# Transformer layers with top-2 mixture-of-experts routing over 256 tokens

A Trainium2 kernel in Tile, and a series of changes to it. Each change is traced through the code, then its result is given.

The kernel runs mixing, cross-attention, a 32-expert layer and further attention layers on 256 tokens held in `x`. In the expert layer, expert 0 is computed for all tokens, and experts 1 to 31 run in 16 `UNITS`: `select`, `take` and `put` gather up to 32 tokens per expert into `xs2`, `up` and `down` stream weight chunks of 256 rows by 512 columns, and `scatter`, or `add` for the last two units, adds the result to `x`; `overflow` handles tokens past the 32nd slot. `nextraw` hands a weight load the next buffer from the chain `raws`, and a chunk is multiplied either as high and low parts or, if native, directly in float32. `stream` calls `tick` after each chunk, and `at` schedules the gathers, PSUM reads and scatters by tick between the matmuls. Tile derives waits from the order in which the code emits accesses and gives each tag its `bufs` slots; `keep` wraps an instruction in `tc.keep_in_program_order`.

## The kernel

This version passes the check below. Parts that the changes do not touch are left out, as marked.

~~~python
import collections
import functools
import itertools
import math
from contextlib import ExitStack
import numpy as np
import concourse.bass as bass
import concourse.tile as tile
from concourse import mybir
from concourse._compat import with_exitstack
F32 = mybir.dt.float32
F32R = mybir.dt.float32r
I32 = mybir.dt.int32
AF = mybir.ActivationFunctionType
ALU = mybir.AluOpType
AX = mybir.AxisListType
P = 128
T = 256
NT = T // P
D = 1024
KD = D // P
KC = 2
RAW = 4
MOE_RAW = 15
LAG = 3
PAST = 12
E0_DOWN = 44
E0_FIRST = 3
OVER = 11
GAINS = 8
ADDS = 3
ADDX = (2, 5, 3, 7)
NATIVE = (3, 11)
NATIVE_FROM = 3
NATIVE_TO = 13
NATIVE_END = ()
EPS = 1e-6
NEG = -1e30
BUCKET_FROM = [16, 19, 21, 24, 27, 31, 35, 40, 46, 52, 59, 67, 77, 87, 99, 113]
def _bucket(d):
    return d if d < 16 else 16 + sum(d >= b for b in BUCKET_FROM) - 1
def make_consts():
    i = np.arange(P)
    s, c = i[:, None], i[None, :]
    f = np.float32
    cols = {}
    cols["ident"] = (s == c).astype(f)
    cols["tri16"] = ((s <= c) & (s // 64 == c // 64)).astype(f) / f(16.0)
    cols["nlincl"] = -(s >= c).astype(f)
    cols["nones"] = -np.ones((P, P), f)
    cols["ones"] = np.ones((P, P), f)
    cols["before"] = (s < c).astype(f)
    cols["kltq"] = (s < c).astype(f)
# ... lines 54 to 56 left out
    cols["comb"] = ((s // 64 == e) & (s % 32 == r)).astype(f)
    cols["slots"] = np.broadcast_to(np.arange(32, dtype=f) - f(1000), (P, 32))
    cols["index"] = i.astype(f)[:, None]
    cols["down_from"] = np.broadcast_to(64 - np.arange(32, dtype=f), (P, 32))
    cols["order"] = np.broadcast_to(np.arange(32, dtype=f), (P, 32))
    oh = np.zeros((P, 384), f)
    for j in range(384):
        if j <= 255:
            oh[_bucket(255 - j), j] = 1.0
        else:
            oh[32, j] = NEG
    cols["bucket"] = oh
# ... lines 69 to 75 left out
    where, at = {}, 0
    for k in sum(GROUPS, ()):
        where[k] = (at, cols[k].shape[1])
        at += cols[k].shape[1]
    table = np.ascontiguousarray(np.concatenate([cols[k] for k in where], 1).astype(f))
    return table, where
GROUPS = (("ident", "ones", "before", "comb", "slots", "index", "down_from", "order"), ("tri16", "bucket"),
          ("cos", "sin", "cneg", "kltq", "nlincl", "nones"))
CONSTS, WHERE = make_consts()
@with_exitstack
def forward(ctx: ExitStack, tc: tile.TileContext, a: dict, out: bass.AP, dbg=None, upto=99):
    nc = tc.nc
    mm = nc.tensor.matmul
    const = ctx.enter_context(tc.tile_pool(name="const", bufs=1))
    big = ctx.enter_context(tc.tile_pool(name="big", bufs=1))
    wraw = ctx.enter_context(tc.tile_pool(name="wraw", bufs=RAW))
    whi = ctx.enter_context(tc.tile_pool(name="whi", bufs=4))
    wlo = ctx.enter_context(tc.tile_pool(name="wlo", bufs=4))
    tmp = ctx.enter_context(tc.tile_pool(name="tmp", bufs=2))
    gbp = ctx.enter_context(tc.tile_pool(name="gbp", bufs=1))
    sml = ctx.enter_context(tc.tile_pool(name="sml", bufs=3))
    psm = ctx.enter_context(tc.tile_pool(name="psm", bufs=4, space=bass.MemoryType.PSUM))
    pst = ctx.enter_context(tc.tile_pool(name="pst", bufs=2, space=bass.MemoryType.PSUM))
    psa = ctx.enter_context(tc.tile_pool(name="psa", bufs=2, space=bass.MemoryType.PSUM))
    dram = ctx.enter_context(tc.tile_pool(name="dram", bufs=1, space=bass.MemoryType.DRAM))
    def new(pool, shape, dt=F32, name="t", **kw):
        return pool.tile(shape, dt, name=name, tag=name, **kw)
    def bcast_rows(ap, n=P):
        return bass.AP(tensor=ap.tensor, offset=ap.offset, ap=[[0, n]] + [list(x) for x in ap.ap])
    x = new(big, [P, NT, D], name="x")
    ctab = {}
    def constants(pool, names, eng):
        first, end = WHERE[names[0]][0], sum(WHERE[names[-1]])
        v = new(pool, [P, end - first], name="c_" + names[0])
        eng.dma_start(out=v, in_=a["consts"][:, first:end])
        for k in names:
            ctab[k] = v[:, WHERE[k][0] - first:sum(WHERE[k]) - first]
# ... lines 113 to 119 left out
    def rstd_of(ss, n, dim, name):
        v = new(sml, [P, 8], name="v_" + name)
        nc.vector.tensor_scalar(v[:, :n], ss, 1.0 / dim, EPS, op0=ALU.mult, op1=ALU.add)
        r = new(sml, [P, 8], name="r_" + name)
        nc.gpsimd.tensor_tensor(r[:, :n], v[:, :n], mhalf[:, :n], op=ALU.pow)
        return r
    def gain(ap, pool=gbp, eng=nc.sync):
        g = new(pool, [P, D], name="gain")
        eng.dma_start(out=g, in_=bcast_rows(ap))
        return g
    def split(pool, shape, name):
        return new(pool, shape, F32R, name=name + "h"), new(pool, shape, F32R, name=name + "l")
    def free(ins):
        return ins
    def transpose_split(src, hi, lo, t, nk, scale=None, order=free):
# ... lines 135 to 141 left out
        else:
            nc.scalar.activation(h, ps[:, :nk], AF.Copy, scale=scale)
            nc.vector.scalar_tensor_tensor(l, ps[:, :nk], scale, h.bitcast(F32), op0=ALU.mult, op1=ALU.subtract)
    def new_h(pool=big, pre="h"):
        return [split(pool, [P, 4, T], pre + n) for n in "AB"]
    def slices(*halves):
        return [(h[0][:, k], h[1][:, k]) for h in halves for k in range(h[0].shape[1])]
    class Norm:
        def __init__(self, g, pool=big, pre="h"):
            self.g, self.h = g, new_h(pool, pre)
            self.ss = new(sml, [P, 2, NT], name="ss" + pre)
        def feed(self, src, t, half, order=free):
            hs = slice(half * 512, half * 512 + 512)
            xg = new(tmp, [P, 512], name="xg")
            order(nc.vector.tensor_mul(xg, src, self.g[:, hs]))
            transpose_split(xg, *self.h[half], t, 4, order=order)
            sq = new(tmp, [P, 512], name="sq", bufs=1)
            order(nc.scalar.activation(sq, src, AF.Square, accum_out=self.ss[:, half, t:t + 1]))
        def done(self):
            s2 = new(sml, [P, NT], name="s2")
            nc.vector.tensor_add(s2, self.ss[:, 0], self.ss[:, 1])
            self.r = rstd_of(s2, NT, D, "n")
            self.xs = slices(*self.h)
            return self
        def scale(self, t):
            return self.r[:, t:t + 1]
    def norm_rows(src, g, out):
        ss = new(sml, [P, 1], name="ss")
        nc.scalar.activation(out, src, AF.Square, accum_out=ss)
        r = rstd_of(ss, 1, D, "n")
        nc.vector.scalar_tensor_tensor(out, src, r[:, 0:1], g, op0=ALU.mult, op1=ALU.mult)
    def scaled(dst, src, r, eng):
        if eng == "s":
            nc.scalar.activation(dst, src, AF.Copy, scale=r)
        else:
            nc.vector.tensor_scalar(dst, src, r, None, op0=ALU.mult)
    def keep(ins):
        return tc.keep_in_program_order(ins)
    def chunk(pool, tag, kc, n, dt=F32):
        v = new(pool, [P, KC, 512], dt, name=tag, **({"bufs": 2} if tag == "Y" else {}))
        return v if n == 512 else v.rearrange("p k n -> p (k n)")[:, 0:kc * n].rearrange("p (k n) -> p k n", n=n)
    def load(parts, kc, n, pool=wraw, tag="raw"):
        raw = chunk(pool, tag, kc, n)
        at = 0
        for src in parts:
            w = src.shape[1]
            nc.sync.dma_start(out=raw[:, :kc, at:at + w], in_=src.rearrange("(k p) n -> p k n", p=P))
            at += w
        return raw
    def high(raw, kc, n, order=free):
        h = chunk(whi, "wh", kc, n, F32R)
        order(nc.scalar.activation(h[:, :kc], raw[:, :kc], AF.Copy))
        return h
    def low(raw, h, kc, n, order=free):
        l = chunk(wlo, "wl", kc, n, F32R)
        order(nc.vector.tensor_sub(l[:, :kc], raw[:, :kc], h[:, :kc].bitcast(F32)))
        return l
    def halves(raw, kc, n, *order):
        h = high(raw, kc, n, *order)
        return h, low(raw, h, kc, n, *order)
    def wload(parts, kc, n):
        return halves(load(parts, kc, n), kc, n)
# ... lines 204 to 208 left out
        def go(t, k0, kc, wh, wl):
            for i, (part, ww) in enumerate(((0, wh), (1, wh), (0, wl))):
                for k in range(kc):
                    mm(ps[t][:, :n], xs[k0 + k][part][:, t * P:(t + 1) * P], ww[:, k, :n],
                       start=(k0 == 0 and i == 0 and k == 0), stop=(k0 + kc == nk and i == 2 and k == kc - 1))
# ... lines 214 to 225 left out
    def add_to_x(xs, W, then=None):
        for half in range(2):
            hs = slice(half * 512, (half + 1) * 512)
            def evac(t, ps):
                nc.vector.tensor_add(x[:, t, hs], x[:, t, hs], ps)
                if then:
                    then(x[:, t, hs], t, half)
            dense(xs, [W[:, hs]], 512, evac, tail=3 if half else 1)
    def dump(name, ap):
        if dbg is not None and name in dbg:
            nc.sync.dma_start(out=dbg[name], in_=ap)
# ... lines 237 to 245 left out
    mp = mix.enter_context(tc.tile_pool(name="mixp", bufs=1))
# ... lines 247 to 307 left out
    bdram = dram.tile([8, 384], F32, name="bdram")
    nc.gpsimd.dma_start(out=bdram, in_=brow)
    rdram = dram.tile([P, 8 * 384], F32, name="rdram")
# ... lines 311 to 336 left out
    def rows_into(dst, nrm):
        return lambda t, ps: scaled(dst[:, t], ps, nrm.scale(t), "sv"[t])
# ... lines 339 to 359 left out
    def rows_T(dst, nrm, scale=1.0):
        def evac(t, pp):
            qm = new(tmp, [P, 512], name="rows")
            scaled(qm, pp, nrm.scale(t), "vs"[t])
            ps = new(pst, [P, 4, P], name="tp")
            for k in range(4):
                nc.tensor.transpose(ps[:, k, :], qm[:, k * P:(k + 1) * P], ident)
            nc.scalar.activation(dst[:, :, t * P:(t + 1) * P], ps, AF.Copy, scale=scale)
        return evac
# ... lines 369 to 398 left out
    def softmax_scores(h, ps, qT, kT, rows, j):
        mm(ps[:, 0:256], qT[rows, j, P:2 * P], kT[rows, j, 0:256], start=True, stop=True)
        mm(ps[:, 256:384], qT[rows, j, 0:P], kT[rows, j, 0:P], start=True, stop=True)
# ... lines 402 to 412 left out
    def transpose_probs(p, pool):
        ps = new(pst, [P, 512], name="tp")
        for b in range(3):
            nc.tensor.transpose(ps[:, b * P:(b + 1) * P], p[:, b * P:(b + 1) * P], ident)
        pT = new(pool, [P, 3, P], name="pT", bufs=2)
        nc.any.tensor_copy(pT, ps[:, 0:384].rearrange("p (b q) -> p b q", b=3))
        return pT
# ... lines 420 to 442 left out
    def gates(nrm, zg, W, base, bias=None):
        for i in range(4):
            def evac(t, ps):
                dst = zg[:, i // 2, t, (i % 2) * 512:(i % 2) * 512 + 512]
                if bias is None:
                    scaled(dst, ps, nrm.scale(t), "s")
                else:
                    nc.vector.scalar_tensor_tensor(dst, ps, nrm.scale(t), bias[:, i * 512:(i + 1) * 512], op0=ALU.mult, op1=ALU.add)
            dense(nrm.xs, [W[:, base + 512 * i:base + 512 * (i + 1)]], 512, evac)
    def gate_tanh(zg):
        for i in range(2):
            nc.scalar.activation(zg[:, i], zg[:, i], AF.Tanh, scale=0.5)
# ... lines 455 to 457 left out
            def evac(t, ps):
                nc.vector.scalar_tensor_tensor(zg[:, 0, t, hs], zg[:, 0, t, hs], 1.0, ps, op0=ALU.add, op1=ALU.mult)
# ... lines 460 to 465 left out
            def evac(t, ps):
                nc.vector.scalar_tensor_tensor(zg[:, 1, t, hs], zg[:, 1, t, hs], 1.0, ps, op0=ALU.add, op1=ALU.mult)
                nc.vector.tensor_add(zg[:, 0, t, hs], zg[:, 0, t, hs], zg[:, 1, t, hs])
                transpose_split(zg[:, 0, t, hs], *m, t, 4, scale=0.5)
# ... lines 470 to 486 left out
    rowp = rawstack.enter_context(tc.tile_pool(name="rowp", bufs=1, reuse_waits="tile"))
    moeraw = rawstack.enter_context(tc.tile_pool(name="moeraw", bufs=MOE_RAW, reuse_waits="tile"))
    def finish():
        for t in range(NT):
            nc.sync.dma_start(out=out[0, t * P:(t + 1) * P, :], in_=x[:, t])
    if upto <= 1:
        return finish()
    with tc.tile_pool(name="crossp", bufs=1, reuse_waits="tile") as cp:
# ... lines 495 to 513 left out
        for h in range(4):
            p = pm[h]
            pt = new(pst, [P, NT, T], name="tp")
            for b in range(2):
                for t in range(NT):
                    nc.tensor.transpose(pt[:, b, t * P:(t + 1) * P], p[:, t, b * P:(b + 1) * P], ident)
            pT = new(cp, [P, NT, T], name="pTc", bufs=2)
            nc.any.tensor_copy(pT, pt)
            po = new(psa, [P, 512], name="at")
            for b in range(2):
                mm(po[:, 0:T], vc[:, b, h * P:(h + 1) * P], pT[:, b], start=(b == 0), stop=(b == 1))
            nc.scalar.activation(oT[0][:, h], po[:, 0:T], AF.Copy)
            nc.vector.tensor_sub(oT[1][:, h], po[:, 0:T], oT[0][:, h].bitcast(F32))
        gmoe = gain(a["g_moe"][0])
        xgm = new(cp, [P, NT, D], name="xgm")
        ssm = new(sml, [P, 2, NT], name="ssm")
        hTf = [new(big, [P, 4, T], F32R, name=n).bitcast(F32) for n in ("hAh", "hBh")]
        pl = []
        def logits(t, half):
            for k in range(4 * half, 4 * half + 4):
                keep(mm(pl[t][:, 0:36], hTf[half][:, k % 4, t * P:(t + 1) * P], wr[:, k], start=(k == 0), stop=(k == KD - 1)))
        def feed_moe(src, t, half):
            hs = slice(half * 512, half * 512 + 512)
            if half and t == 0:
                pl.extend(new(psm, [P, 512], name="mm") for _ in range(NT))
                for i in range(NT):
                    logits(i, 0)
            nc.vector.tensor_mul(xgm[:, t, hs], src, gmoe[:, hs])
            ps = new(pst, [P, 4, P], name="tp")
            for k in range(4):
                keep(nc.tensor.transpose(ps[:, k, :], xgm[:, t, half * 512 + k * P:half * 512 + (k + 1) * P], ident))
            sq = new(tmp, [P, 512], name="sq", bufs=1)
            nc.scalar.activation(sq, src, AF.Square, accum_out=ssm[:, half, t:t + 1])
            nc.scalar.copy(hTf[half][:, :, t * P:(t + 1) * P], ps)
            if half and t:
                logits(0, 1)
        xr = new(rowp, [P, NT, D], name="xr")
        wr = new(rowp, [P, KD, 36], name="wr")
        nc.gpsimd.dma_start(out=wr[:, :, 0:4], in_=a["w_router_group"][0].rearrange("(k p) n -> p k n", p=P))
# ... lines 553 to 558 left out
        nc.vector.tensor_add(ss, ssm[:, 0], ssm[:, 1])
        rm = rstd_of(ss, NT, D, "m")
        logits(1, 1)
        lg = new(rowp, [P, NT, 36], name="lg")
        for t in range(NT):
            nc.vector.scalar_tensor_tensor(lg[:, t], pl[t][:, 0:36], rm[:, t:t + 1], rb, op0=ALU.mult, op1=ALU.add)
        for t in range(NT):
            keep(nc.scalar.activation(xr[:, t], xgm[:, t], AF.Copy, scale=rm[:, t:t + 1]))
    if upto <= 2:
        return finish()
    moe = ExitStack()
    mp = moe.enter_context(tc.tile_pool(name="moep", bufs=1, reuse_waits="tile"))
    mp2 = moe.enter_context(tc.tile_pool(name="moep2", bufs=1, reuse_waits="tile"))
    shared = [(big, "hAl"), (big, "hAh"), (big, "hBh")] + [(wraw, "raw")] * RAW
    free = [(moeraw, "raw")] * MOE_RAW + [(big, n) for n in ("kTc", "vc", "hBl")] + [(gbp, "gain")]
    raws = itertools.chain(shared[3:] + free + shared[:1], [(mp, "Y")] * 2, shared[3:] + free + shared[:1], itertools.cycle(shared[3:] + free + shared[:3]))
    closing = []
    def nextraw():
        return next(v for v in raws if not closing or v[0] is not big or v[1] in ("kTc", "vc"))
    wg, wu, wd = a["w_exp_gate"][0], a["w_exp_up"][0], a["w_exp_down"][0]
    def product(lhs, W, nk):
        acc = [new(psa, [P, 512], name="at") for _ in range(NT)]
        for k0 in range(0, nk, KC):
            raw = load([W[k0 * P:(k0 + KC) * P, :]], KC, 512, *nextraw())
            for t in range(NT):
                for k in range(KC):
                    keep(mm(acc[t], lhs(k0 + k, t), raw[:, k], start=(k0 + k == 0), stop=(k0 + k == nk - 1)))
                yield
        return acc
    e0 = []
    def expert0():
        def rows(k, t):
            return hTf[k // 4][:, k % 4, t * P:(t + 1) * P]
        acc = yield from product(rows, wg[0], KD)
        yield
        h0 = new(mp, [P, NT, 512], name="Y", bufs=2)
        for t in range(NT):
# ... lines 596 to 603 left out
        for t in range(NT):
            ps = new(pst, [P, 4, P], name="tp")
            for k in range(4):
                keep(nc.tensor.transpose(ps[:, k, :], h0[:, t, k * P:(k + 1) * P], ident))
            keep(nc.scalar.copy(hT0[:, :, t * P:(t + 1) * P], ps))
        e0.append(hT0)
    def expert0_down():
        hT0 = e0[0]
        for half in range(2):
            hs = slice(half * 512, (half + 1) * 512)
            acc = yield from product(lambda k, t: hT0[:, k, t * P:(t + 1) * P], wd[0, :, hs], 4)
            for t in range(NT):
                keep(nc.vector.scalar_tensor_tensor(x[:, t, hs], acc[t], wt[:, t, 0:1], x[:, t, hs], op0=ALU.mult, op1=ALU.add))
    side = expert0()
    for _ in range(E0_FIRST):
        next(side)
    def s3(name, n):
        return new(mp, [P, NT, n], name=name)
    def b3(v, n):
        return v.to_broadcast([P, NT, n])
    counting = new(rowp, [P, 2, P], F32R, name="counting")
    before, ones = counting[:, 0], counting[:, 1]
    nc.gpsimd.tensor_copy(before, cst("before"))
    nc.gpsimd.tensor_copy(ones, cst("ones"))
    def each(v):
        return v.rearrange("p t (g o) -> p t g o", o=1).to_broadcast([P, NT, 4, 8])
    def by_group(v):
        return v.rearrange("p t (g e) -> p t g e", g=4)
    tt, stt = nc.vector.tensor_tensor, nc.vector.scalar_tensor_tensor
    order, down_from = cst("order"), cst("down_from")
    def first_max(v, n, name, op=ALU.is_equal):
        m, at, mi, oh = s3("m" + name, 1), s3("at" + name, n), s3("mi" + name, 1), s3("oh" + name, n)
        nc.vector.tensor_reduce(m, v, axis=AX.X, op=ALU.max)
        for t in range(NT):
            stt(at[:, t], v[:, t], m[:, t], down_from[:, 0:n], op0=ALU.is_equal, op1=ALU.mult)
        nc.vector.tensor_reduce(mi, at, axis=AX.X, op=ALU.max)
        keep(tt(oh, at, b3(mi, n), op=op))
        return m, oh
    gm, others = first_max(lg[:, :, 0:4], 4, "g", ALU.not_equal)
    em = s3("em", 32)
    stt(by_group(em), each(others), NEG, by_group(lg[:, :, 4:36]), op0=ALU.mult, op1=ALU.add)
    m1, oh1 = first_max(em, 32, "a")
    em2 = s3("em2", 32)
    stt(em2, oh1, -3e38, em, op0=ALU.mult, op1=ALU.add)
    m2, oh2 = first_max(em2, 32, "b")
    am = new(mp, [P, NT, 32], F32R, name="am")
    keep(tt(am, oh1, oh2, op=ALU.add))
    pk = new(psm, [P, NT, 32], name="mm")
    keep(mm(pk[:, 0], before, am[:, 0], start=True, stop=True))
    keep(mm(pk[:, 1], before, am[:, 1], start=True, stop=False))
    keep(mm(pk[:, 1], ones, am[:, 0], start=False, stop=True))
    key = s3("key", 32)
    keep(stt(key, am.bitcast(F32), -1000.0, pk, op0=ALU.mult, op1=ALU.add))
    xs2 = [new(mp, [P, KD, 3, 2, 32], F32R, name="xs%d" % i) for i in range(2)]
    hs2 = []
    for v in xs2:
        nc.gpsimd.memset(v[:, :, 1].bitcast(F32), 0.0)
    comb = cst("comb")
    slots = cst("slots")
    sels, Yg, sT = {}, {}, {}
    UNITS = [(1 + 2 * u, 2 + 2 * u) for u in range(7)] + [(15,)] + [(2 * u, 2 * u + 1) for u in range(8, 16)]
    last = len(UNITS) - 1
    agenda, clock = collections.defaultdict(list), [0]
    def at(n, fn, *args):
        if n <= 0:
            fn(*args)
        else:
            agenda[clock[0] + n].append((fn, args))
    def tick():
        clock[0] += 1
        for fn, args in agenda.pop(clock[0], ()):
            fn(*args)
    def flush():
        while agenda:
            tick()
    def select(u):
        n = sum(len(v) for v in UNITS[u:u + 2])
        e0 = UNITS[u][0]
        sel = sels[u] = new(mp2, [P, NT, 4, 32], name="sel")
        if n < 4:
            nc.gpsimd.memset(sel[:, :, n:], 0.0)
        keep(tt(sel[:, :, 0:n], key[:, :, e0:e0 + n].rearrange("p t (e o) -> p t e o", o=1).to_broadcast([P, NT, n, 32]),
                slots[:, None, None, :].to_broadcast([P, NT, n, 32]), op=ALU.is_equal))
    def take(u, k0):
        ps = new(pst, [P, 4, 2, 2, 32], name="tp")
        for k in range(4):
            for t in range(NT):
                keep(mm(ps[:, k].rearrange("p u e r -> p (u e r)"), xr[:, t, (k0 + k) * P:(k0 + k + 1) * P],
                        sels[u][:, t].rearrange("p e r -> p (e r)"), start=(t == 0), stop=(t == NT - 1)))
        return ps
    def put(k0, ps, units=(0, 1)):
        views = [(xs2[i][:, k0:k0 + 4, 0::2], ps[:, :, i]) for i in units]
        for v, src in views:
            keep(nc.scalar.copy(v[:, :, :, 0], src))
        for v, src in views:
            keep(tt(v[:, :, :, 1], src, v[:, :, :, 0].bitcast(F32), op=ALU.subtract))
    def gather(u, first, step, lag):
        select(u)
        for i in range(2):
            at(first + step * i, lambda k0: at(lag, put, k0, take(u, k0)), 4 * i)
    wt = s3("wt", 32)
    def shares():
        ge, gs, pg, e2, den = s3("ge", 4), s3("gs", 1), s3("pg", 1), s3("e2", 1), s3("den", 1)
        keep(tt(ge, lg[:, :, 0:4], b3(gm, 4), op=ALU.subtract))
        keep(tt(e2, m2, m1, op=ALU.subtract))
        keep(nc.scalar.activation(ge, ge, AF.Exp))
        keep(nc.scalar.activation(e2, e2, AF.Exp))
        yield
        keep(nc.vector.tensor_reduce(gs, ge, axis=AX.X, op=ALU.add))
        keep(nc.vector.tensor_scalar(den, e2, 1.0, None, op0=ALU.add))
        yield
        keep(nc.vector.reciprocal(pg, gs))
        keep(nc.vector.reciprocal(den, den))
        yield
        keep(tt(den, den, pg, op=ALU.mult))
        yield
        keep(tt(e2, e2, den, op=ALU.mult))
        keep(tt(wt, oh1, b3(den, 32), op=ALU.mult))
        yield
        keep(tt(oh2, oh2, b3(e2, 32), op=ALU.mult))
        yield
        keep(tt(wt, wt, oh2, op=ALU.add))
    ids = new(mp, [1, 17], I32, name="ids")
    wodram = dram.tile([16, T], F32, name="wodram")
    iddram = dram.tile([17], I32, name="iddram")
    def past_slots():
        wo = s3("wo", 32)
        keep(stt(wo, key, -968.0, wt, op0=ALU.is_ge, op1=ALU.mult))
        pc = new(pst, [P, 512], name="tp")
        pw = pc[:, 256:512]
        for t in range(NT):
            keep(nc.tensor.transpose(pw[0:32, t * P:(t + 1) * P], wo[:, t], ident))
        for t in range(NT):
            keep(mm(pc[0:32, 0:1], am.bitcast(F32)[:, t], cst("ones")[:, 0:1], start=(t == 0), stop=(t == NT - 1)))
        yield
        fl = new(mp, [32, 1], name="fl")
        keep(nc.vector.tensor_scalar(fl, pc[0:32, 0:1], 32.5, None, op0=ALU.is_ge))
        keep(nc.vector.memset(fl[0:1], 0.0))
        woT = new(tmp, [P, 512], name="xg")[0:32, 0:T]
        keep(nc.vector.tensor_copy(woT, pw[0:32, 0:T]))
        keep(mm(pc[0:32, 1:2], cst("before")[0:32, 0:32], fl, start=True, stop=True))
        yield
        pos = new(mp, [32, 1], name="pos")
        keep(nc.vector.tensor_copy(pos, pc[0:32, 1:2]))
        pick = new(mp, [32, 16], name="pick")
        keep(nc.vector.tensor_scalar(pick, order[0:32, 0:16], pos, fl, op0=ALU.is_equal, op1=ALU.mult))
        keep(mm(pc[0:1, 16:32], cst("index")[0:32], pick, start=True, stop=True))
        keep(mm(pc[0:1, 32:33], fl, cst("ones")[0:32, 0:1], start=True, stop=True))
        keep(mm(pw[0:16], pick, woT, start=True, stop=True))
        yield
        keep(nc.vector.tensor_copy(ids, pc[0:1, 16:33]))
        wos = new(tmp, [P, 512], name="xg")[0:16, 0:T]
        keep(nc.vector.tensor_copy(wos, pw[0:16]))
        nc.gpsimd.dma_start(out=wodram, in_=wos)
        nc.gpsimd.dma_start(out=iddram.rearrange("(o n) -> o n", o=1), in_=ids)
    def parts(xf, e, nk, last, acc, W, col):
        def go(k0, *ww):
            for w in ww:
                for k in range(KC):
                    lhs = xf[:, k0 + k, e * 64:e * 64 + P]
                    keep(mm(acc, lhs.bitcast(F32) if len(ww) == 1 else lhs, w[:, k],
                            start=(e == 0 and k0 == 0 and w is ww[0] and k == 0),
                            stop=(e == last and k0 + KC == nk and w is ww[-1] and k == KC - 1)))
        return [(W[k0 * P:(k0 + KC) * P, col:col + 512], functools.partial(go, k0)) for k0 in range(0, nk, KC)]
    ahead, ready = collections.deque(), collections.deque()
    def stream(chunks, unit, native=NATIVE):
        for i, (src, go) in enumerate(chunks):
            if ready:
                go(*ready.popleft())
            else:
                raw = ahead.popleft() if ahead else load([src], KC, 512, *nextraw())
                go(*([raw] if i in native and NATIVE_FROM <= unit <= NATIVE_TO else halves(raw, KC, 512, keep)))
            tick()
    def flat(v):
        return v.rearrange("p k a b c -> p k (a b c)")
    def weights(u):
        ex = UNITS[u]
        n = len(ex)
        sel = sels[u - u % 2][:, :, u % 2 * 2:u % 2 * 2 + 2]
        selw = new(mp2, [P, NT, 2, 2, 32], name="selw")
        if n < 2:
            nc.gpsimd.memset(selw, 0.0)
        for d in range(2):
            nc.gpsimd.tensor_tensor(selw[:, :, 0:n, d], sel[:, :, 0:n],
                                    wt[:, :, ex[0]:ex[0] + n].rearrange("p t (e o) -> p t e o", o=1).to_broadcast([P, NT, n, 32]),
                                    op=ALU.mult)
        ps = new(psm, [P, 512], name="mm")
        def turn():
            for t in range(NT):
                nc.tensor.transpose(ps[:, t * P:(t + 1) * P], selw[:, t].rearrange("p e d r -> p (e d r)"), ident)
            at(LAG, read)
        def read():
            sT[u] = new(mp, [P, T], name="selT", bufs=4)
            keep(nc.scalar.copy(sT[u], ps[:, 0:T]))
        at(2, turn)
    def up_chunks(u, G=None, U=None):
        return [c for e, x_ in enumerate(UNITS[u]) for acc, W in ((G, wg), (U, wu))
                for c in parts(flat(xs2[u % 2]), e, KD, len(UNITS[u]) - 1, acc, W[x_], 0)]
    def up(u):
        G, U = new(psm, [P, 512], name="mm"), new(psm, [P, 512], name="mm")
        at(2 if u else PAST, weights, u)
        stream(up_chunks(u, G, U), u)
        gu = [new(tmp, [P, 512], name="rows") for _ in range(2)]
        ps = new(psm, [P, 2, 4, 64], name="mm")
        def read(i, v):
            keep(nc.scalar.copy(gu[i], v))
            for k in range(4):
                keep(mm(ps[:, i, k], gu[i][:, k * P:(k + 1) * P], comb, start=True, stop=True))
        def hidden():
            if u < 2:
                hs2.append(new(mp, [P, 4, 3, 2, 32], F32R, name="hs%d" % u))
                nc.gpsimd.memset(hs2[u][:, :, 1].bitcast(F32), 0.0)
            hs = hs2[u % 2]
            hid = new(mp2, [P, 4, 64], name="hid")
            keep(nc.scalar.activation(hid, ps[:, 0], AF.Sigmoid))
            keep(nc.vector.tensor_mul(hid, hid, ps[:, 0]))
            keep(nc.vector.tensor_mul(hid, hid, ps[:, 1]))
            hv = hid.rearrange("p k (e r) -> p k e r", e=2)
            keep(nc.scalar.copy(hs[:, :, 0::2, 0], hv))
            keep(tt(hs[:, :, 0::2, 1], hv, hs[:, :, 0::2, 0].bitcast(F32), op=ALU.subtract))
        at(LAG - 4, read, 0, G)
        at(LAG, read, 1, U)
        at(LAG + 2, hidden)
    def down_chunks(u, Y=(None, None)):
        return [c for e, x_ in enumerate(UNITS[u]) for half in range(2)
                for c in parts(flat(hs2[u % 2]), e, 4, len(UNITS[u]) - 1, Y[half], wd[x_], half * 512)]
    def down(u):
        Y = [new(psa, [P, 512], name="at") for _ in range(2)]
        stream(down_chunks(u, Y), u)
        Yg[u] = new(mp, [P, 2, 512], name="Y", bufs=2)
        for half in range(2):
            at(LAG - 2 + 2 * half, lambda *v: keep(nc.scalar.copy(*v)), Yg[u][:, half], Y[half])
    def scatter(units, first, step, lag):
        def piece(t, half):
            hs = slice(half * 512, (half + 1) * 512)
            ps = new(pst, [P, 512], name="tp")
            for i, u in enumerate(units):
                mm(ps, sT[u][:, t * P:(t + 1) * P], Yg[u][:, half], start=(i == 0), stop=(i == len(units) - 1))
            at(lag, read, t, half, hs, ps)
        def read(t, half, hs, ps):
            keep(nc.vector.tensor_add(x[:, t, hs], x[:, t, hs], ps))
        for half in range(2):
            for t in range(NT):
                at(first + step * (2 * half + t), piece, t, half)
    def to_all(v):
        ps = new(pst, [P, 512], name="tp")
        keep(mm(ps, cst("ones")[0:1], v[0:1], start=True, stop=True))
        at(LAG, lambda: keep(nc.scalar.copy(v, ps)))
    sums = []
    both = [(t, half) for half in range(2) for t in range(NT)]
    def hs(half):
        return slice(half * 512, half * 512 + 512)
    def add(t, half, u):
        lhs, rhs = (ident, x[:, t, hs(half)]) if u is None else (sT[u][:, t * P:(t + 1) * P], Yg[u][:, half])
        keep(mm(sums[half][t], lhs, rhs, start=(u is None), stop=(u == last)))
    def overflow():
        n = nc.values_load(ids[0:1, 16:17], min_val=0, max_val=15)
        hTo = [new(big, [P, 4, T], F32R, name=v).bitcast(F32) for v in ("hAh", "hBh")]
        hh = new(big, [P, 4, T], F32R, name="hAl").bitcast(F32)
        with tc.For_i(0, n, 1) as i:
            idt = new(mp, [1, 1], I32, name="idt")
            nc.sync.dma_start(out=idt, in_=iddram[bass.ds(i, 1)].rearrange("(o n) -> o n", o=1))
            for t in range(NT):
                for half in range(2):
                    hs = slice(half * 512, half * 512 + 512)
                    ps = new(pst, [P, 4, P], name="tp")
                    for k in range(4):
                        nc.tensor.transpose(ps[:, k, :], xr[:, t, half * 512 + k * P:half * 512 + (k + 1) * P], ident)
                    nc.scalar.copy(hTo[half][:, :, t * P:(t + 1) * P], ps)
            wot = new(mp, [P, NT], name="wot")
            nc.sync.dma_start(out=wot, in_=wodram[bass.ds(i, 1)].rearrange("o (t p) -> p (o t)", p=P))
            e = nc.values_load(idt[0:1, 0:1], min_val=0, max_val=31)
            for j in range(4):
                js = slice(j * P, (j + 1) * P)
                pg_, pu_ = new(psa, [P, 512], name="at"), new(psa, [P, 512], name="at")
                for ps, W in ((pg_, wg), (pu_, wu)):
                    ww = new(wraw, [P, KD, P], name="raw")
                    nc.sync.dma_start(out=ww, in_=W[bass.ds(e, 1), :, js].rearrange("o (k p) n -> p (o k) n", p=P))
                    for k in range(KD):
                        mm(ps[:, 0:T], ww[:, k], hTo[k // 4][:, k % 4], start=(k == 0), stop=(k == KD - 1))
                sg = new(tmp, [P, 512], name="rows")
                nc.scalar.activation(sg[:, 0:T], pg_[:, 0:T], AF.Sigmoid)
                nc.vector.tensor_mul(sg[:, 0:T], sg[:, 0:T], pg_[:, 0:T])
                nc.vector.tensor_mul(hh[:, j], sg[:, 0:T], pu_[:, 0:T])
            for half in range(2):
                hsl = slice(half * 512, (half + 1) * 512)
                py = [new(psa, [P, 512], name="at") for _ in range(NT)]
                for k0 in range(0, 4, KC):
                    ww = new(wraw, [P, KC, 512], name="raw")
                    nc.sync.dma_start(out=ww, in_=wd[bass.ds(e, 1), k0 * P:(k0 + KC) * P, hsl].rearrange("o (k p) n -> p (o k) n", p=P))
                    for t in range(NT):
                        for k in range(KC):
                            mm(py[t], hh[:, k0 + k, t * P:(t + 1) * P], ww[:, k], start=(k0 + k == 0), stop=(k0 + k == 3))
                for t in range(NT):
                    stt(x[:, t, hsl], py[t], wot[:, t:t + 1], x[:, t, hsl], op0=ALU.mult, op1=ALU.add)
    def spread(side, step=1):
        if next(side, at) is not at:
            at(step, spread, side, step)
    first = [load([src], KC, 512, *nextraw()) for src, _ in up_chunks(0)[:4]]
    firsth = [high(v, KC, 512, keep) for v in first]
    select(0)
    taken = [take(0, k0) for k0 in (0, 4)]
    for i in range(2):
        ready.append((firsth[i], low(first[i], firsth[i], KC, 512, keep)))
    for i in range(2):
        put(4 * i, taken[i], (0,))
    for i in range(2, 4):
        ready.append((firsth[i], low(first[i], firsth[i], KC, 512, keep)))
    for i in range(2):
        at(2, put, 4 * i, taken[i], (1,))
    at(LAG + 1, spread, shares())
    spread(side, 2)
    at(PAST, spread, past_slots(), LAG)
    at(E0_DOWN, spread, expert0_down())
    for u in range(last + 1):
        if u == last:
            closing.append(True)
        if u == last - 1:
            gf, g12 = xr[:, 0], xr[:, 1]
            nc.gpsimd.dma_start(out=gf[0:1], in_=bcast_rows(a["g_final"], 1))
            nc.gpsimd.dma_start(out=g12[0:1], in_=bcast_rows(a["norm_attn_2"][0], 1))
            nc.gpsimd.tensor_tensor(g12[0:1], g12[0:1], gf[0:1], op=ALU.mult)
            for i, (v, half) in enumerate(itertools.product((gf, g12), range(2))):
                at(GAINS + 2 * i, to_all, v[:, half * 512:half * 512 + 512])
        up(u)
        if u == OVER:
            for (src, _), v in zip(down_chunks(u - 1) + up_chunks(u + 1), itertools.takewhile(lambda v: v not in shared, raws)):
                ahead.append(load([src], KC, 512, *v))
            overflow()
        if u % 2 and u < last:
            gather(u + 1, 1, 2, 3)
        if u == last:
            sums.extend([new(psm, [P, 512], name="mm") for _ in range(NT)] for _ in range(2))
            for v, n in zip(both, ADDX):
                at(n, add, *v, None)
        if u:
            down(u - 1)
            if u % 2 == 0:
                scatter([u - 2, u - 1], LAG + 2, 3, 2)
    Y = [new(psa, [P, 512], name="at") for _ in range(2)]
    Yg[last] = new(mp, [P, 2, 512], name="Y", bufs=2)
    n3 = Norm(g12)
    ss2 = new(sml, [P, 2, NT], name="ss2")
    def rows_out(half):
        keep(nc.scalar.copy(Yg[last][:, half], Y[half]))
    for i, v in enumerate(both):
        at(ADDS + i, add, *v, last - 1)
    chunks = down_chunks(last, Y)
    stream([chunks[i] for i in (0, 1, 4, 5, 2, 3, 6, 7)], NATIVE_TO, NATIVE_END)
    flush()
    rows_out(0)
    rows_out(1)
    xg, tp = {}, {}
    def feed(v):
        t, half = v
        xg[v] = new(tmp, [P, 512], name="xg")
        keep(nc.vector.tensor_mul(xg[v], sums[half][t], g12[:, hs(half)]))
    def turn(v):
        tp[v] = new(pst, [P, 4, P], name="tp")
        for k in range(4):
            keep(nc.tensor.transpose(tp[v][:, k, :], xg[v][:, k * P:(k + 1) * P], ident))
    def place(v, part):
        t, half = v
        h, l = (w[:, :, t * P:(t + 1) * P] for w in n3.h[half])
        if part == 0:
            keep(nc.scalar.activation(h, tp[v], AF.Copy))
        else:
            keep(nc.vector.tensor_sub(l, tp[v], h.bitcast(F32)))
    def store(v):
        t, half = v
        keep(nc.scalar.copy(x[:, t, hs(half)], sums[half][t]))
    a0, a1, b0, b1 = both
    for v in (a0, a1):
        add(*v, last)
        store(v)
        feed(v)
    turn(a0)
    add(*b0, last)
    place(a0, 0)
    place(a0, 1)
    turn(a1)
    add(*b1, last)
    store(b0)
    feed(b0)
# ... lines 988 to 996 left out
    place(b1, 1)
    for t, half in both:
        sq = new(tmp, [P, 512], name="sq", bufs=1)
        nc.scalar.activation(sq, x[:, t, hs(half)], AF.Square, accum_out=n3.ss[:, half, t:t + 1])
    n3.done()
    for t, half in both:
        v = x[:, t, hs(half)]
        nc.vector.tensor_mul(v, v, gf[:, hs(half)])
        sq = new(tmp, [P, 512], name="sq", bufs=1)
        nc.scalar.activation(sq, v, AF.Square, accum_out=ss2[:, half, t:t + 1])
# ... lines 1007 to 1020 left out
    const2 = ctx.enter_context(tc.tile_pool(name="const2", bufs=1, reuse_waits="tile"))
# ... lines 1022 to 1024 left out
    def heads8(v):
        return v.rearrange("p (h d) -> p h d", h=8)
    def layer(l, nrm, nxt):
        lam_init = 0.8 - 0.6 * math.exp(-0.3 * l)
        W = a["w_in_2"][l]
        tc.keep_in_program_order(nc.scalar.preload_act_table_set("natural_log_exp_and_others"))
        with tc.tile_pool(name="attp%d" % l, bufs=1, reuse_waits="tile") as ap:
# ... lines 1032 to 1045 left out
            def to_T(src, dst, t, scale=1.0):
                ps = new(pst, [P, 4, P], name="tp")
                for k in range(4):
                    nc.tensor.transpose(ps[:, k, :], src[:, k * P:(k + 1) * P], ident)
                nc.scalar.activation(dst[:, :, t * P:(t + 1) * P], ps, AF.Copy, scale=scale)
# ... lines 1051 to 1055 left out
                    def times(o, v, c):
                        nc.vector.scalar_tensor_tensor(o, v, r, c.to_broadcast(list(o.shape)), op0=ALU.mult, op1=ALU.mult)
# ... lines 1058 to 1111 left out
            def diag(v):
                return v.rearrange("p (b q) -> p b q", b=3)[:, 0::2]
# ... lines 1114 to 1146 left out
        F = Wf.shape[1] // 2
        NF = F // P
        with tc.tile_pool(name="ffnp%d" % l, bufs=1, reuse_waits="tile") as fp:
            gT = split(fp, [P, NF, T], "gT")
            for b in range(F // 256):
                def evac(t, ps):
                    sg = new(tmp, [P, 512], name="rows")[:, 0:256]
                    r = n5.scale(t)
                    nc.scalar.activation(sg, ps[:, 0:256], AF.Sigmoid, scale=r)
                    nc.vector.scalar_tensor_tensor(sg, ps[:, 0:256], r, sg, op0=ALU.mult, op1=ALU.mult)
                    nc.vector.scalar_tensor_tensor(sg, ps[:, 256:512], r, sg, op0=ALU.mult, op1=ALU.mult)
                    transpose_split(sg, gT[0][:, 2 * b:2 * b + 2], gT[1][:, 2 * b:2 * b + 2], t, 2)
# ... lines 1159 to 1167 left out
        def __init__(self):
            self.g = gain(a["norm_final_2"])
            self.ss = new(sml, [P, 2, NT], name="ssl")
        def feed(self, src, t, half):
            sq = new(tmp, [P, 512], name="sq", bufs=1)
            nc.scalar.activation(sq, src, AF.Square, accum_out=self.ss[:, half, t:t + 1])
            nc.vector.tensor_mul(src, src, self.g[:, half * 512:half * 512 + 512])
            if half:
                s2 = new(sml, [P, 1], name="sl2")
                nc.vector.tensor_add(s2, self.ss[:, 0, t:t + 1], self.ss[:, 1, t:t + 1])
                r = rstd_of(s2, 1, D, "l")
                nc.vector.tensor_scalar(x[:, t], x[:, t], r[:, 0:1], None, op0=ALU.mult)
                nc.sync.dma_start(out=out[0, t * P:(t + 1) * P, :], in_=x[:, t])
        def done(self):
            return None
    layer(1, n4, Last)
_INS = ['x', 'mem', 'g_mem', 'rel_bias', 'g_mix', 'w_in', 'w_alpha_up', 'b_alpha', 'g_gla_head', 'w_proj_gla',
# ... lines 1185 to 1188 left out
def kernel(**inputs):
# ... lines 1190 to 1193 left out
    for name in _INS + ["consts"]:
        v = CONSTS if name == "consts" else np.ascontiguousarray(inputs[name])
        arrays[f"in_{name}_dram"] = v
        args[name] = nc.dram_tensor(f"in_{name}_dram", v.shape, mybir.dt.from_np(v.dtype), kind="ExternalInput").ap()
    out = nc.dram_tensor("out_dram", (1, T, D), F32, kind="ExternalOutput").ap()
# ... lines 1199 to 1203 left out
~~~

## The check

Each version is built for the chip and then run in the instruction-level simulator with its race detector on. The run must end, and the outputs must be finite and agree with the reference within bounds. A version can fail by a data race (a PSUM bank conflict among them), a semaphore race, a deadlock, NaN or inf, wrong values, a read of memory that it has not written, or a refusal by the build. The simulator fills memory that was never written with NaN and refuses most reads of bytes that still belong to an earlier tile. Tile gives a tile its slot at its first write; tiles of one tag take their slots in the order in which the code first writes them, while other ready work may be reordered; a deadlock over slots is found when the kernel is built.

## Change 1, to the kernel above

~~~diff
--- before.py
+++ after.py
@@ -28,9 +28,7 @@
 E0_FIRST = 3
 OVER = 11
 GAINS = 8
-ADDS = 3
-ADDX = (2, 5, 3, 7)
-NATIVE = (3, 11)
+NATIVE = (3,11)
 NATIVE_FROM = 3
 NATIVE_TO = 13
 NATIVE_END = ()
@@ -574,7 +572,7 @@
     raws = itertools.chain(shared[3:] + free + shared[:1], [(mp, "Y")] * 2, shared[3:] + free + shared[:1], itertools.cycle(shared[3:] + free + shared[:3]))
     closing = []
     def nextraw():
-        return next(v for v in raws if not closing or v[0] is not big or v[1] in ("kTc", "vc"))
+        return next(v for v in raws if not closing or v[0] not in (big, gbp) or v[1] in ("kTc", "vc"))
     wg, wu, wd = a["w_exp_gate"][0], a["w_exp_up"][0], a["w_exp_down"][0]
     def product(lhs, W, nk):
         acc = [new(psa, [P, 512], name="at") for _ in range(NT)]
@@ -849,13 +847,6 @@
         ps = new(pst, [P, 512], name="tp")
         keep(mm(ps, cst("ones")[0:1], v[0:1], start=True, stop=True))
         at(LAG, lambda: keep(nc.scalar.copy(v, ps)))
-    sums = []
-    both = [(t, half) for half in range(2) for t in range(NT)]
-    def hs(half):
-        return slice(half * 512, half * 512 + 512)
-    def add(t, half, u):
-        lhs, rhs = (ident, x[:, t, hs(half)]) if u is None else (sT[u][:, t * P:(t + 1) * P], Yg[u][:, half])
-        keep(mm(sums[half][t], lhs, rhs, start=(u is None), stop=(u == last)))
     def overflow():
         n = nc.values_load(ids[0:1, 16:17], min_val=0, max_val=15)
         hTo = [new(big, [P, 4, T], F32R, name=v).bitcast(F32) for v in ("hAh", "hBh")]
@@ -919,7 +910,7 @@
         if u == last:
             closing.append(True)
         if u == last - 1:
-            gf, g12 = xr[:, 0], xr[:, 1]
+            gf, g12 = new(gbp, [P, D], name="gain"), chunk(moeraw, "raw", KC, 512).rearrange("p k n -> p (k n)")
             nc.gpsimd.dma_start(out=gf[0:1], in_=bcast_rows(a["g_final"], 1))
             nc.gpsimd.dma_start(out=g12[0:1], in_=bcast_rows(a["norm_attn_2"][0], 1))
             nc.gpsimd.tensor_tensor(g12[0:1], g12[0:1], gf[0:1], op=ALU.mult)
@@ -932,22 +923,26 @@
             overflow()
         if u % 2 and u < last:
             gather(u + 1, 1, 2, 3)
-        if u == last:
-            sums.extend([new(psm, [P, 512], name="mm") for _ in range(NT)] for _ in range(2))
-            for v, n in zip(both, ADDX):
-                at(n, add, *v, None)
         if u:
             down(u - 1)
             if u % 2 == 0:
                 scatter([u - 2, u - 1], LAG + 2, 3, 2)
+    sums = [[new(psm, [P, 512], name="mm") for _ in range(NT)] for _ in range(2)]
     Y = [new(psa, [P, 512], name="at") for _ in range(2)]
     Yg[last] = new(mp, [P, 2, 512], name="Y", bufs=2)
     n3 = Norm(g12)
     ss2 = new(sml, [P, 2, NT], name="ss2")
+    def hs(half):
+        return slice(half * 512, half * 512 + 512)
+    def add(t, half, u):
+        lhs, rhs = (ident, x[:, t, hs(half)]) if u is None else (sT[u][:, t * P:(t + 1) * P], Yg[u][:, half])
+        keep(mm(sums[half][t], lhs, rhs, start=(u is None), stop=(u == last)))
     def rows_out(half):
         keep(nc.scalar.copy(Yg[last][:, half], Y[half]))
+    both = [(t, half) for half in range(2) for t in range(NT)]
     for i, v in enumerate(both):
-        at(ADDS + i, add, *v, last - 1)
+        at(1 + i, add, *v, None)
+        at(5 + i, add, *v, last - 1)
     chunks = down_chunks(last, Y)
     stream([chunks[i] for i in (0, 1, 4, 5, 2, 3, 6, 7)], NATIVE_TO, NATIVE_END)
     flush()
~~~

The change moves `gf` and `g12` from `xr` to `gain` and a `moeraw` tile, bars closing `nextraw` from `gbp`, and creates and schedules the `sums` accumulation after the unit loop. Two things are to be checked: whether every weight tile that `nextraw` places in `gain` gets its slot without waiting on `gf`, and whether `add` reads `x` only after the last `scatter` has updated it.

`raws` ends in a cycle of 26 entries, one of them `gain`. Counted from 0, `gain` stands at 22, 48 and 72 + 26m, hence at 332. Before `up(14)` the printed calls use 325 entries: 8 for expert 0, 316 chunks, 1 dropped by `takewhile`. Up to seven more in the unprinted lines of `expert0` still leave entry 332 inside `up(14)`. `closing` is appended only at unit 15, so the new bar does not cover that load.

`gbp` has one slot, and `gf` takes it before `up(14)`. The weight tile therefore waits for `gf`, which is still read by `nc.vector.tensor_mul(v, v, gf[:, hs(half)])`. That `v` is `x` copied from `sums`; `sums` needs `Yg[14]`, that needs unit 14's `G` and `U`, and those need the waiting tile. The circle is closed. Later loads fill `wraw`, `moeraw`, `kTc` and `vc` behind the stopped chunk.

The last `scatter` emits its reads at ticks 7, 10, 13 and 16 of `up(15)`, before any `add`, so `x` itself is ordered. Slot allocation still cannot finish.

Verdict: it deadlocks.

Result: the version deadlocked.

~~~text
DeadlockException: Deadlock detected!
Tile gain_6552 (needed by I-6553, InstDMACopy from kernel.py::186) is waiting for a slot of tag 'gain' (without tag= or offset=, a tile's tag is its name) of pool 'gbp' (bufs=1); all of that tag's slots are held by gain_6509.
Tile raw_6807 (needed by I-6808, InstDMACopy from kernel.py::186) is waiting for a slot of tag 'raw' (without tag= or offset=, a tile's tag is its name) of pool 'moeraw' (bufs=15); all of that tag's slots are held by raw_6510, raw_6641, raw_6653, raw_6664, raw_6676, raw_6687, raw_6707, raw_6718, raw_6728, raw_6743, raw_6747, raw_6763, raw_6773, raw_6783, raw_6796.
[cut]
~~~

## Change 2, to the kernel above

~~~diff
--- before.py
+++ after.py
@@ -28,9 +28,7 @@
 E0_FIRST = 3
 OVER = 11
 GAINS = 8
-ADDS = 3
-ADDX = (2, 5, 3, 7)
-NATIVE = (3, 11)
+NATIVE = (3,11)
 NATIVE_FROM = 3
 NATIVE_TO = 13
 NATIVE_END = ()
@@ -849,13 +847,6 @@
         ps = new(pst, [P, 512], name="tp")
         keep(mm(ps, cst("ones")[0:1], v[0:1], start=True, stop=True))
         at(LAG, lambda: keep(nc.scalar.copy(v, ps)))
-    sums = []
-    both = [(t, half) for half in range(2) for t in range(NT)]
-    def hs(half):
-        return slice(half * 512, half * 512 + 512)
-    def add(t, half, u):
-        lhs, rhs = (ident, x[:, t, hs(half)]) if u is None else (sT[u][:, t * P:(t + 1) * P], Yg[u][:, half])
-        keep(mm(sums[half][t], lhs, rhs, start=(u is None), stop=(u == last)))
     def overflow():
         n = nc.values_load(ids[0:1, 16:17], min_val=0, max_val=15)
         hTo = [new(big, [P, 4, T], F32R, name=v).bitcast(F32) for v in ("hAh", "hBh")]
@@ -932,22 +923,26 @@
             overflow()
         if u % 2 and u < last:
             gather(u + 1, 1, 2, 3)
-        if u == last:
-            sums.extend([new(psm, [P, 512], name="mm") for _ in range(NT)] for _ in range(2))
-            for v, n in zip(both, ADDX):
-                at(n, add, *v, None)
         if u:
             down(u - 1)
             if u % 2 == 0:
                 scatter([u - 2, u - 1], LAG + 2, 3, 2)
+    sums = [[new(psm, [P, 512], name="mm") for _ in range(NT)] for _ in range(2)]
     Y = [new(psa, [P, 512], name="at") for _ in range(2)]
     Yg[last] = new(mp, [P, 2, 512], name="Y", bufs=2)
     n3 = Norm(g12)
     ss2 = new(sml, [P, 2, NT], name="ss2")
+    def hs(half):
+        return slice(half * 512, half * 512 + 512)
+    def add(t, half, u):
+        lhs, rhs = (ident, x[:, t, hs(half)]) if u is None else (sT[u][:, t * P:(t + 1) * P], Yg[u][:, half])
+        keep(mm(sums[half][t], lhs, rhs, start=(u is None), stop=(u == last)))
     def rows_out(half):
         keep(nc.scalar.copy(Yg[last][:, half], Y[half]))
+    both = [(t, half) for half in range(2) for t in range(NT)]
     for i, v in enumerate(both):
-        at(ADDS + i, add, *v, last - 1)
+        at(1 + i, add, *v, None)
+        at(5 + i, add, *v, last - 1)
     chunks = down_chunks(last, Y)
     stream([chunks[i] for i in (0, 1, 4, 5, 2, 3, 6, 7)], NATIVE_TO, NATIVE_END)
     flush()
~~~

The change creates the four `sums` tiles after the unit loop and schedules the adds of `x` and of unit `last - 1` during the final down stream. Two things are to be checked: whether the four `psm` slots can all come free before `sums` is first written, and whether each `sums` tile takes its `start` matmul first, from an `x` that `scatter` has finished.

`psm` has four slots, and unit 15 uses four `mm` tiles. The tile in `weights` is created at tick 2 of `up(15)`, written at 4 and copied at 7. `G` is copied when that stream ends, since `LAG - 4` is negative. `U` is copied at tick 3 and `ps` is read by `hidden` at tick 5 of `down(14)`, which has 8 ticks. `sums` is first written at tick 1 of the next stream, and none of those readers needs `sums`, so all four slots come free.

The adds with `u` None run at ticks 1 to 4, those of `last - 1` at 5 to 8, and those of `last` after `flush()`. Each tile thus meets `start=(u is None)` first. Each `[P, 512]` float32 tile fills one 2 KiB bank, so by the Trainium skill's PSUM page its `first_mm` clears no other sum's bits.

The last `scatter`, of units 12 and 13, emits its updates at ticks 7, 10, 13 and 16 of `up(15)`, ahead of every add, so Tile orders the reads of `x` behind them. `Yg[14]` is copied at ticks 1 and 3, before tick 5.

Verdict: it passes the check.

Result: the version passed the check.

## Change 3, on top of change 2

~~~diff
--- before.py
+++ after.py
@@ -28,9 +28,9 @@
 E0_FIRST = 3
 OVER = 11
 GAINS = 8
-NATIVE = (3,11)
+NATIVE = (3, 8, 13)
 NATIVE_FROM = 3
-NATIVE_TO = 13
+NATIVE_TO = 12
 NATIVE_END = ()
 EPS = 1e-6
 NEG = -1e30
@@ -675,13 +675,9 @@
         while agenda:
             tick()
     def select(u):
-        n = sum(len(v) for v in UNITS[u:u + 2])
-        e0 = UNITS[u][0]
         sel = sels[u] = new(mp2, [P, NT, 4, 32], name="sel")
-        if n < 4:
-            nc.gpsimd.memset(sel[:, :, n:], 0.0)
-        keep(tt(sel[:, :, 0:n], key[:, :, e0:e0 + n].rearrange("p t (e o) -> p t e o", o=1).to_broadcast([P, NT, n, 32]),
-                slots[:, None, None, :].to_broadcast([P, NT, n, 32]), op=ALU.is_equal))
+        keep(tt(sel, key[:, :, 2 * u:2 * u + 4].rearrange("p t (e o) -> p t e o", o=1).to_broadcast([P, NT, 4, 32]),
+                slots[:, None, None, :].to_broadcast([P, NT, 4, 32]), op=ALU.is_equal))
     def take(u, k0):
         ps = new(pst, [P, 4, 2, 2, 32], name="tp")
         for k in range(4):
@@ -725,7 +721,7 @@
     wodram = dram.tile([16, T], F32, name="wodram")
     iddram = dram.tile([17], I32, name="iddram")
     def past_slots():
-        wo = s3("wo", 32)
+        wo = s3("em2", 32)
         keep(stt(wo, key, -968.0, wt, op0=ALU.is_ge, op1=ALU.mult))
         pc = new(pst, [P, 512], name="tp")
         pw = pc[:, 256:512]
@@ -736,7 +732,6 @@
         yield
         fl = new(mp, [32, 1], name="fl")
         keep(nc.vector.tensor_scalar(fl, pc[0:32, 0:1], 32.5, None, op0=ALU.is_ge))
-        keep(nc.vector.memset(fl[0:1], 0.0))
         woT = new(tmp, [P, 512], name="xg")[0:32, 0:T]
         keep(nc.vector.tensor_copy(woT, pw[0:32, 0:T]))
         keep(mm(pc[0:32, 1:2], cst("before")[0:32, 0:32], fl, start=True, stop=True))
~~~

The change alters the native chunk set and range, makes `select` read four fixed columns of `key`, gives `wo` the `em2` tag, and drops the memset of `fl[0:1]`. Two things are to be checked: whether columns `2 * u` to `2 * u + 3` are the experts of `UNITS[u]` and `UNITS[u + 1]` at every call, and whether `overflow` never adds expert 0 a second time.

`UNITS` starts `(1, 2), (3, 4)` and reaches `(15,)` at index 7; from index 8 a unit is `(2 * u, 2 * u + 1)`. `select` is called with even `u`. At `u` = 0 it now compares columns 0 to 3, while its units hold experts 1 to 4; at 2, 4 and 6 the columns are also one too low. Only from `u` = 8 do they match.

`up` multiplies the gathered rows by `wg[x_]` of expert e, and `weights` multiplies the selection of e - 1 by `wt` of e. `wt` is zero outside a token's two experts, so a token in one of e's 32 slots but not sent to e - 1 gets nothing from e. Every token routed to group 1, experts 8 to 15, loses at least its lower expert this way, unless it is past that expert's 32nd slot and `overflow` adds it.

Without the memset, `fl[0:1]` is 1 when expert 0 has 33 or more tokens. `overflow` would then add its tokens from slot 32 on again, after `expert0_down` added all of them. That second fault needs such a crowded expert; the shifted selection acts already at `select(0)`. The output misses expert terms and has wrong values.

Verdict: it gives wrong values.

Result: the version gave wrong values.

~~~text
output 0 (1, 256, 1024): relative error 9.520e-01 (under 2e-2 is asked for); farthest at (0, 46, 964): 26.21088981628418 for -22.872262954711914
~~~

## Change 4, on top of change 2

~~~diff
--- before.py
+++ after.py
@@ -27,8 +27,7 @@
 E0_DOWN = 44
 E0_FIRST = 3
 OVER = 11
-GAINS = 8
-NATIVE = (3,11)
+NATIVE = (3, 8, 13)
 NATIVE_FROM = 3
 NATIVE_TO = 13
 NATIVE_END = ()
@@ -572,7 +571,7 @@
     raws = itertools.chain(shared[3:] + free + shared[:1], [(mp, "Y")] * 2, shared[3:] + free + shared[:1], itertools.cycle(shared[3:] + free + shared[:3]))
     closing = []
     def nextraw():
-        return next(v for v in raws if not closing or v[0] is not big or v[1] in ("kTc", "vc"))
+        return next(v for v in raws if not closing or v[0] not in (big, gbp) or v[1] in ("kTc", "vc"))
     wg, wu, wd = a["w_exp_gate"][0], a["w_exp_up"][0], a["w_exp_down"][0]
     def product(lhs, W, nk):
         acc = [new(psa, [P, 512], name="at") for _ in range(NT)]
@@ -909,13 +908,12 @@
     for u in range(last + 1):
         if u == last:
             closing.append(True)
-        if u == last - 1:
-            gf, g12 = xr[:, 0], xr[:, 1]
+            gf, g12 = new(gbp, [P, D], name="gain"), new(mp, [P, D], name="xs0")
             nc.gpsimd.dma_start(out=gf[0:1], in_=bcast_rows(a["g_final"], 1))
             nc.gpsimd.dma_start(out=g12[0:1], in_=bcast_rows(a["norm_attn_2"][0], 1))
             nc.gpsimd.tensor_tensor(g12[0:1], g12[0:1], gf[0:1], op=ALU.mult)
             for i, (v, half) in enumerate(itertools.product((gf, g12), range(2))):
-                at(GAINS + 2 * i, to_all, v[:, half * 512:half * 512 + 512])
+                at(4 + 2 * i, to_all, v[:, half * 512:half * 512 + 512])
         up(u)
         if u == OVER:
             for (src, _), v in zip(down_chunks(u - 1) + up_chunks(u + 1), itertools.takewhile(lambda v: v not in shared, raws)):
@@ -943,11 +941,11 @@
     for i, v in enumerate(both):
         at(1 + i, add, *v, None)
         at(5 + i, add, *v, last - 1)
+    at(5, rows_out, 0)
     chunks = down_chunks(last, Y)
     stream([chunks[i] for i in (0, 1, 4, 5, 2, 3, 6, 7)], NATIVE_TO, NATIVE_END)
+    rows_out(1)
     flush()
-    rows_out(0)
-    rows_out(1)
     xg, tp = {}, {}
     def feed(v):
         t, half = v
~~~

The change loads `gf` into `gain` and `g12` into `xs0` at the last unit, bars closing `nextraw` from `gbp`, makes more chunks native, and issues `rows_out` earlier. Two things are to be checked: whether `to_all` and `scatter` can share the two `tp` slots without a circular wait, and whether the earlier tiles of `gain` and `xs0` are finished with before `gf` and `g12` need them.

In `up(15)`, `to_all` writes `tp` tiles at ticks 4, 6, 8 and 10, copied 3 ticks later; `scatter` writes at 5, 8, 11 and 14, read 2 ticks later. With two slots, the write at 6 waits for reads at 7. At 8, `scatter` takes the other slot and `to_all` waits for the copy at 9. The write at 10 waits for the read at 10, the write at 11 for the copy at 11, and at 14 both are free.

The reads and the `high` and `low` of a chunk are wrapped in `keep`, so a read can stand behind the `high` or `low` of at most one chunk emitted after the waiting matmul. That chunk needs a `wh` or `wl` slot from four chunks earlier, already ahead on TensorE. No circle forms.

`closing` is set before `gf` is written, and `nextraw` then skips `gbp`, so no weight tile follows `gf` into `gain`; the earlier one was consumed by emitted chunks. `xs2[0]` is last read by `up(14)`, and `up(15)` reads `xs2[1]`. `rows_out(0)` at tick 5 follows `Y[0]`'s fourth and last chunk, and `rows_out(1)` follows the stream.

Verdict: it passes the check.

Result: the version passed the check.

## Change 5, on top of change 2

~~~diff
--- before.py
+++ after.py
@@ -28,9 +28,9 @@
 E0_FIRST = 3
 OVER = 11
 GAINS = 8
-NATIVE = (3,11)
+NATIVE = (3, 8, 13)
 NATIVE_FROM = 3
-NATIVE_TO = 13
+NATIVE_TO = 12
 NATIVE_END = ()
 EPS = 1e-6
 NEG = -1e30
@@ -572,7 +572,7 @@
     raws = itertools.chain(shared[3:] + free + shared[:1], [(mp, "Y")] * 2, shared[3:] + free + shared[:1], itertools.cycle(shared[3:] + free + shared[:3]))
     closing = []
     def nextraw():
-        return next(v for v in raws if not closing or v[0] is not big or v[1] in ("kTc", "vc"))
+        return next(v for v in raws if not closing or v[0] not in (big, gbp) or v[1] in ("kTc", "vc"))
     wg, wu, wd = a["w_exp_gate"][0], a["w_exp_up"][0], a["w_exp_down"][0]
     def product(lhs, W, nk):
         acc = [new(psa, [P, 512], name="at") for _ in range(NT)]
@@ -910,7 +910,7 @@
         if u == last:
             closing.append(True)
         if u == last - 1:
-            gf, g12 = xr[:, 0], xr[:, 1]
+            gf, g12 = new(gbp, [P, D], name="gain"), chunk(moeraw, "raw", KC, 512).rearrange("p k n -> p (k n)")
             nc.gpsimd.dma_start(out=gf[0:1], in_=bcast_rows(a["g_final"], 1))
             nc.gpsimd.dma_start(out=g12[0:1], in_=bcast_rows(a["norm_attn_2"][0], 1))
             nc.gpsimd.tensor_tensor(g12[0:1], g12[0:1], gf[0:1], op=ALU.mult)
~~~

The change alters the native chunk set and range, moves `gf` and `g12` from `xr` to `gain` and a `moeraw` tile, and bars closing `nextraw` from `gbp`. Two things are to be checked: whether the weight loads can go on with one `moeraw` slot held by `g12`, and whether every weight tile that `nextraw` places in `gain` gets its slot without waiting on `gf`.

`moeraw` has 15 slots, and `g12` leaves 14. A lap of `raws` asks for 15 tiles there, so the fifteenth waits for the readers of the first. Those readers belong to an earlier chunk and need no later load, so this alone only delays a load.

`gbp` has one slot, taken by `gf` before `up(14)`. Entry 332 of `raws`, counted from 0, is `gain` (72 + 26 · 10). The printed calls use 325 entries before `up(14)`: 8 for expert 0, 316 chunks and 1 dropped by `takewhile`. Up to seven more in the unprinted part of `expert0` keep entry 332 within `up(14)`, while `closing` is still empty and the bar on `gbp` is off.

That weight tile waits for `gf`. `gf` is held for `nc.vector.tensor_mul(v, v, gf[:, hs(half)])`, whose `v` comes from `sums`, which needs `Yg[14]`, thus unit 14's `G` and `U`, thus the waiting chunk. The circle is closed. Kept reads behind that chunk stop, so four `wraw` tiles and fourteen `moeraw` tiles beside `g12` stay held, and the build finds a deadlock.

Verdict: it deadlocks.

Result: the version deadlocked.

~~~text
DeadlockException: Deadlock detected!
Tile gain_6510 (needed by I-6511, InstDMACopy from kernel.py::186) is waiting for a slot of tag 'gain' (without tag= or offset=, a tile's tag is its name) of pool 'gbp' (bufs=1); all of that tag's slots are held by gain_6467.
Tile raw_6771 (needed by I-6772, InstDMACopy from kernel.py::186) is waiting for a slot of tag 'raw' (without tag= or offset=, a tile's tag is its name) of pool 'moeraw' (bufs=15); all of that tag's slots are held by raw_6468, raw_6599, raw_6611, raw_6622, raw_6634, raw_6645, raw_6665, raw_6676, raw_6686, raw_6701, raw_6711, raw_6727, raw_6737, raw_6747, raw_6760.
[cut]
~~~

## Change 6, on top of change 2

~~~diff
--- before.py
+++ after.py
@@ -28,7 +28,7 @@
 E0_FIRST = 3
 OVER = 11
 GAINS = 8
-NATIVE = (3,11)
+NATIVE = (3, 8, 13)
 NATIVE_FROM = 3
 NATIVE_TO = 13
 NATIVE_END = ()
@@ -909,8 +909,7 @@
     for u in range(last + 1):
         if u == last:
             closing.append(True)
-        if u == last - 1:
-            gf, g12 = xr[:, 0], xr[:, 1]
+            gf, g12 = new(gbp, [P, D], name="gain"), new(mp, [P, D], name="xs0")
             nc.gpsimd.dma_start(out=gf[0:1], in_=bcast_rows(a["g_final"], 1))
             nc.gpsimd.dma_start(out=g12[0:1], in_=bcast_rows(a["norm_attn_2"][0], 1))
             nc.gpsimd.tensor_tensor(g12[0:1], g12[0:1], gf[0:1], op=ALU.mult)
~~~

The change makes more chunks native and allocates and loads `gf` in `gain` and `g12` in `xs0` at the last unit instead of in `xr` one unit earlier. Two things are to be checked: whether every weight tile that `nextraw` places in `gain` during closing gets its slot without waiting on `gf`, and whether all reads of `xs2[0]` precede the first write of `g12`.

Once `closing` is set, `nextraw` skips only entries of `big` other than `kTc` and `vc`. Of the 26 entries in the cycle, `hBl`, `hAl`, `hAh` and `hBh` drop out; 22 remain, and `(gbp, "gain")` is one. The closing loads are 16 in `up(15)`, 8 in `down(14)` and 8 in the final stream, 32 in all, so one of the first 22 lands in `gain`.

`gf` takes the only `gain` slot before `up(15)`, so that weight tile waits for `gf`. `gf` is held for `nc.vector.tensor_mul(v, v, gf[:, hs(half)])`, which reads `x` stored from `sums`. `sums` takes both `Yg[last - 1]`, from `down(14)`, and `Yg[last]`, which depends on `up(15)`. At least one of the two needs the waiting chunk, and the circle is closed. Kept `tp` reads and weight conversions behind it stop too, so the two `tp` slots and those of `wraw` and `moeraw` stay held.

`xs2[0]` is last read in `up(14)`, since `up(15)` uses `xs2[1]`, and `g12` is written after that. The `xs0` slot is sound; the `gain` slot stops the build.

Verdict: it deadlocks.

Result: the version deadlocked.

~~~text
DeadlockException: Deadlock detected!
Tile gain_6772 (needed by I-6773, InstDMACopy from kernel.py::186) is waiting for a slot of tag 'gain' (without tag= or offset=, a tile's tag is its name) of pool 'gbp' (bufs=1); all of that tag's slots are held by gain_6717.
Tile tp_6821 (needed by I-6822, InstMatmult from kernel.py::848) is waiting for a slot of tag 'tp' (without tag= or offset=, a tile's tag is its name) of pool 'pst' (bufs=2); all of that tag's slots are held by tp_6782, tp_6818.
Tile raw_7072 (needed by I-7073, InstDMACopy from kernel.py::186) is waiting for a slot of tag 'raw' (without tag= or offset=, a tile's tag is its name) of pool 'wraw' (bufs=4); all of that tag's slots are held by raw_6785, raw_6795, raw_6808, raw_6823.
[cut]
~~~

## Change 7, on top of change 2

~~~diff
--- before.py
+++ after.py
@@ -28,9 +28,9 @@
 E0_FIRST = 3
 OVER = 11
 GAINS = 8
-NATIVE = (3,11)
+NATIVE = (3, 8, 13)
 NATIVE_FROM = 3
-NATIVE_TO = 13
+NATIVE_TO = 14
 NATIVE_END = ()
 EPS = 1e-6
 NEG = -1e30
@@ -675,13 +675,9 @@
         while agenda:
             tick()
     def select(u):
-        n = sum(len(v) for v in UNITS[u:u + 2])
-        e0 = UNITS[u][0]
         sel = sels[u] = new(mp2, [P, NT, 4, 32], name="sel")
-        if n < 4:
-            nc.gpsimd.memset(sel[:, :, n:], 0.0)
-        keep(tt(sel[:, :, 0:n], key[:, :, e0:e0 + n].rearrange("p t (e o) -> p t e o", o=1).to_broadcast([P, NT, n, 32]),
-                slots[:, None, None, :].to_broadcast([P, NT, n, 32]), op=ALU.is_equal))
+        keep(tt(sel, key[:, :, 2 * u:2 * u + 4].rearrange("p t (e o) -> p t e o", o=1).to_broadcast([P, NT, 4, 32]),
+                slots[:, None, None, :].to_broadcast([P, NT, 4, 32]), op=ALU.is_equal))
     def take(u, k0):
         ps = new(pst, [P, 4, 2, 2, 32], name="tp")
         for k in range(4):
@@ -725,7 +721,7 @@
     wodram = dram.tile([16, T], F32, name="wodram")
     iddram = dram.tile([17], I32, name="iddram")
     def past_slots():
-        wo = s3("wo", 32)
+        wo = s3("em2", 32)
         keep(stt(wo, key, -968.0, wt, op0=ALU.is_ge, op1=ALU.mult))
         pc = new(pst, [P, 512], name="tp")
         pw = pc[:, 256:512]
@@ -736,7 +732,6 @@
         yield
         fl = new(mp, [32, 1], name="fl")
         keep(nc.vector.tensor_scalar(fl, pc[0:32, 0:1], 32.5, None, op0=ALU.is_ge))
-        keep(nc.vector.memset(fl[0:1], 0.0))
         woT = new(tmp, [P, 512], name="xg")[0:32, 0:T]
         keep(nc.vector.tensor_copy(woT, pw[0:32, 0:T]))
         keep(mm(pc[0:32, 1:2], cst("before")[0:32, 0:32], fl, start=True, stop=True))
~~~

The change makes more chunks native through unit 14, makes `select` compare four fixed columns of `key`, puts `wo` under the `em2` tag, and drops the memset of `fl[0:1]`. Two things are to be checked: whether `overflow` leaves expert 0 out, and whether the four columns from `2 * u` match the experts in `UNITS[u]` and `UNITS[u + 1]` for every `u` passed to `select`.

`expert0_down` adds `wt[:, t, 0:1]` times expert 0's output for every token. `wo` keeps `wt` where `key` is at least -968, which for a chosen token means slot 32 or later. Without the memset, `fl[0:1]` is 1 when expert 0 has 33 or more tokens, and `overflow` then adds those late tokens a second time. This fault needs that many tokens on expert 0.

`UNITS` holds `(1, 2), (3, 4)` first, `(15,)` at index 7, and `(2 * u, 2 * u + 1)` from index 8. `select(0)` now compares columns 0 to 3 for experts 1 to 4. Calls with `u` = 2, 4 and 6 are one column low as well; calls from 8 on match.

For experts 1 to 15, `up` thus runs the tokens of e - 1 through the weights of e, and `weights` multiplies that selection by `wt` of e. `wt` is zero for a token not sent to e, and a token sent to e without e - 1 was not gathered for e. Every token in group 1, experts 8 to 15, loses its lower expert, unless it is past that expert's 32nd slot and `overflow` adds it. This acts from `select(0)`, before `overflow` is emitted, so the values are wrong whatever expert 0's count is.

Verdict: it gives wrong values.

Result: the version gave wrong values.

~~~text
output 0 (1, 256, 1024): relative error 9.520e-01 (under 2e-2 is asked for); farthest at (0, 46, 964): 26.21088218688965 for -22.872262954711914
~~~
